# A change to a kernel

A Trainium2 kernel in raw Bass. Each change is traced through the code before it is run; then its result is given, and at the end why.

## The inputs

From the reference program:

~~~python
D_MODEL = 1024
BATCH = 1
SEQ = 512
DEPTH = 2
CHUNK = 64
N_MIXERS = 2
N_A_LAYERS = (DEPTH + 1) // 2
N_B_LAYERS = DEPTH // 2
SGU_CHUNK = 2 * CHUNK
SGU_HALF = D_MODEL
SGU_GROUPS = 16
SGU_GROUP_DIM = SGU_HALF // SGU_GROUPS
RWKV_HEAD_DIM = 64
RWKV_HEADS = D_MODEL // RWKV_HEAD_DIM
DECAY_LORA = 64
AAA_LORA = 64
GATE_LORA = 160
GN_EPS = 64e-5
N_SHIFT_MIX = 6
FFN_DIM = 2816
CONV_WIDTH = 3
RMS_EPS = 1e-6
GRID_W = 64
NORM_EPS = 1e-6
NA_HEADS = 8
NA_HEAD_DIM = 64
NA_WIDTH = NA_HEADS * NA_HEAD_DIM
NA_KH_MAX = 8
NA_KW = 16
SSD_D_INNER = D_MODEL
SSD_HEAD_DIM = 64
SSD_HEADS = SSD_D_INNER // SSD_HEAD_DIM
SSD_GROUPS = 4
SSD_STATE = 128
SSD_CONV = 4
SSD_CHUNK = 128
SSD_CONV_DIM = SSD_D_INNER + 2 * SSD_GROUPS * SSD_STATE
DT_MIN = 0.001
DT_MAX = 0.1
EVEN_SPLITS = [NA_WIDTH, 2 * NA_WIDTH, 3 * NA_WIDTH,
               3 * NA_WIDTH + SSD_D_INNER,
               3 * NA_WIDTH + SSD_D_INNER + SSD_CONV_DIM]
EVEN_MIX_WIDTH = NA_WIDTH + SSD_D_INNER
def setup_inputs(seed=0):
    out = dict(first_inputs(seed))
    for name, value in second_inputs(seed + 1).items():
        if name != "x":
            out[name + "_2"] = value
    return out
def setup_inputs(seed=0):
    import zlib
    import numpy as np
    out = dict(_drawn_inputs(seed))
    spreads = {}
    factors = {'sgu_g_v': 3.076,
     'rwkv_w1': 8.0,
     'rwkv_w2': 8.0,
     'rwkv_a1': 8.0,
     'rwkv_a2': 8.0,
     'rwkv_ln_b': 4.823,
     'na_q_norm_2': 8.0,
     'na_k_norm_2': 8.0,
     'na_rel_bias_2': 8.0,
     'ssd_conv_b_2': 5.096,
     'ssd_D_2': 7.26,
     'ssd_out_norm_2': 3.558,
     'odd_mix_norm_2': 8.0,
     'gqa_q_norm_2': 8.0,
     'gqa_k_norm_2': 8.0,
     'ffn_norm_2': 3.324}
    for name, (base, spread) in spreads.items():
        noise = np.random.default_rng([zlib.crc32(name.encode()), seed]).standard_normal(out[name].shape)
        drawn = base * np.exp(spread * noise) if base else spread * noise
        out[name] = __import__('jax').numpy.asarray(drawn.astype(out[name].dtype))
    for name, factor in factors.items():
        out[name] = (out[name] * factor).astype(out[name].dtype)
    return out
~~~

## The kernel

This version passes the check below. Parts that the changes do not touch are left out, as marked.

~~~python
from contextlib import ExitStack, contextmanager
import numpy as np
import concourse.bass as bass
from concourse import mybir
F32 = mybir.dt.float32
F32R = mybir.dt.float32r
ACT = mybir.ActivationFunctionType
ALU = mybir.AluOpType
AX = mybir.AxisListType.X
P = 128
T = 512
D = 1024
KD = D // P
CH = 128
NCH = T // CH
# ... lines 16 to 18 left out
BLOCK = 32
NH = 16
# ... lines 21 to 40 left out
def build(nc, dram, out):
    with ExitStack() as whole:
# ... lines 43 to 66 left out
        psum = whole.enter_context(nc.psum_tensor("psum", [P, 8, T], F32))
# ... lines 68 to 74 left out
        unit_low = whole.enter_context(nc.semaphore("unit_low"))
# ... lines 76 to 108 left out
        def con(name, width=P, off=0, rows_=P):
            a = CONST_AT[name] + off
            return const[0:rows_, a:a + width]
        def col(name, i=0, n=1, rows_=slice(0, P)):
            a = VECTOR_AT[name] + i
            if isinstance(i, int):
                return vec[rows_, a:a + n]
            return vec[rows_, bass.ds(a, n)]
# ... lines 117 to 132 left out
        class Stream:
            def __init__(self, name):
                self.name, self.w = name, dram[name]
                self.parts = PARTS[self.w.shape[2] // P]
                self.units = self.w.shape[0] * len(self.parts)
                self.first = first_unit[name]
                self.body = max(R, 2 * len(self.parts))
                self.groups = self.units // self.body
                self.unrolled = name in ("sgu_in", "even_in", "qkv")
                self.tiles = self.body // len(self.parts)
            def place(self, r):
                m, part = divmod(r, len(self.parts))
                k0, nk = self.parts[part]
                return m, k0, nk, part == len(self.parts) - 1
# ... lines 147 to 214 left out
        def products(pe, name, rhs, taken, ready=None, bank_free=None, after_first=None, after_unit=None, bank_of=None):
            st = Stream(name)
            def body(g):
                for r in range(st.body):
# ... lines 219 to 224 left out
                    elif k0 == 0:
                        if first and bank_free:
                            bank_free(m)
                        wait(pe, taken, g * st.tiles + (m + 1 - st.tiles))
# ... lines 229 to 253 left out
        def split_low(dve, st, g, r, ops=nc.vector):
            nk = st.place(r % st.body)[2]
            dve.wait_ge(unit_high, g * st.body + (st.first + r + 1))
            ops.tensor_tensor(ring_low[:, r % R, 0:nk * P], ring[:, r % R, 0:nk * P],
                                    high_r[:, r % HIGHS, 0:nk * P].bitcast(F32), ALU.subtract).then_inc(unit_low, 1)
# ... lines 259 to 301 left out
        def add_high(act, name, taken, inputs=None, handed=None, squares=None):
            tiles = Stream(name).tiles
            def read(g, m, done):
                act.wait_ge(taken, g * tiles + (m + 1))
# ... lines 306 to 309 left out
        def add_low(dve, name, taken, inputs=None, handed=None):
            tiles = Stream(name).tiles
            def add(g, m, done):
                done()
                x = tile_of(resid, g * tiles + m)
                nc.vector.tensor_tensor(x, psum[:, m, :], x, ALU.add).then_inc(taken, 1)
# ... lines 316 to 318 left out
        def sum_squares(pool, taken, squared, squares_summed, tiles=KD):
            for i in range(tiles):
                x, square = resid[:, i, :], arena[:, SQUARES + i % 2, :] if i else square_sum[:, :]
                pool.wait_ge(taken, i + 1)
# ... lines 323 to 485 left out
        class ToEven(Handed):
            def __init__(self):
                super().__init__(XH, XL, lambda i: col("even_in_g", i))
            def squares(self, act, i, m, totalled, gain_squared, gain_used):
# ... lines 490 to 493 left out
                nc.scalar.activation(square_sum[:, :] if first else arena[:, ZS + m % 2, :], tile_of(resid, i), ACT.Square,
                                     scale=col("final_g", i)).then_inc(gain_squared, 1)
            def sums(self, pool, taken, squared, summed, gain_squared, gain_used):
                for i in range(KD):
                    x, square = resid[:, i, :], arena[:, SQUARES + i % 2, :] if i else shrink[:, :]
                    pool.wait_ge(taken, i + 1)
# ... lines 500 to 510 left out
        def feed_forward(layer, out_name, out_rhs, out_inputs, out_ready=None, out_bank_free=None):
# ... lines 512 to 524 left out
            with phase("gain_ready", "gain_squared", "gain_used", "out_taken", "out_squared", "out_summed", "totalled", "guarded", "rooted", "inverted", "scaled", "biased",
# ... lines 526 to 530 left out
                def _(sp):
                    for name in (out_name, up, down):
                        load_stream(sp, name)
                    if last:
                        for m in range(KD):
                            sp.wait_ge(taken, m + 1)
# ... lines 537 to 561 left out
                def _(act):
# ... lines 563 to 565 left out
                    def read_conv(g, r, done):
# ... lines 567 to 570 left out
                        if r % 2:
                            act.wait_ge(conv_done, g * R + r)
                            nc.scalar.activation(rows[:, r // 2, :], work[:, r - 1, :], ACT.Silu).then_inc(gated, 1)
                    def read_gate(g, r, done):
                        if r % 2 == 0:
                            act.wait_ge(scaled, g * R + (r + 1))
                            wait(act, multiplied, g * 2 + (r // 2 + 1 - 2))
                            nc.scalar.activation(rows[:, r // 2, :], zs(r), ACT.Silu).then_inc(gated, 1)
# ... lines 579 to 587 left out
                def _(dve):
# ... lines 589 to 606 left out
                    def multiply(g, pair, value):
                        dve.wait_ge(gated, g * 2 + (pair + 1))
# ... lines 609 to 629 left out
        def sgu():
            XI, XR, U, YH, VT, MT, WC, V, VG, SQUARED, TOTAL = 0, 8, 16, 24, 32, 44, 52, 56, 58, 62, 63
# ... lines 632 to 634 left out
            wcv = span(WC, 4).rearrange("p (g t) -> p g t", g=NH)
# ... lines 636 to 645 left out
            with phase(*(f"x_loaded{i}" for i in range(KD)), "vec_loaded", "const_loaded", "ws_loaded", "squared", "added", "totalled",
# ... lines 647 to 649 left out
                    (block, *x_loaded, vec_loaded, const_loaded, ws_loaded, squared, added, totalled,
                     rooted, inverted, scaled, taken, v_squared, v_summed, gained, v_turned, v_kept,
                     v_totalled, v_guarded, v_rooted, v_inverted, v_scaled, v_scaled_pool, masked, mixed, kept_act,
                     kept_dve, y_turned, y_made, y_high, y_low, y_low_pool):
                def next_split(eng, split, n):
                    if n < TILES:
                        split(eng, st, n // R, n % R)
                    else:
                        split(eng, Stream(after), 0, n - TILES)
# ... lines 659 to 675 left out
                def _(pe):
                    def turn_v(j):
# ... lines 678 to 680 left out
                        for c in range(NCH):
                            tr = nc.tensor.transpose(psum[:, 5 + j % 2, c * P:(c + 1) * P], arena[:, VG + j % 2, c * P:(c + 1) * P], con("ident"))
# ... lines 683 to 689 stand in the diff
                        if pair >= 4:
                            kept(pe, pair - 4)
                        for g in (2 * pair, 2 * pair + 1):
                            nc.tensor.matmul(psum[:, 4 + pair % 4, g % 2 * 256:g % 2 * 256 + 256].rearrange("p (c f) -> p c f", c=NCH), wcv[:, g, :],
                                             vtv[:, :, g * HD:(g + 1) * HD], start=True, stop=True).then_inc(mixed, 1)
                    def turn_y(j):
# ... lines 696 to 702 left out
                        tr.then_inc(y_turned, 1)
# ... lines 704 to 723 left out
                    products(pe, name, two_parts(XI, XR), scaled, handed.ready(pe), after_unit=beside)
                @block.gpsimd
# ... lines 726 to 733 stand in the diff
                        nc.gpsimd.tensor_tensor(arena[:, SQUARED if i else TOTAL, :], home(i), home(i), ALU.mult).then_inc(v_squared, 1)
                        if i:
# ... lines 736 to 746 left out
                def _(act):
                    def gelu(n):
# ... lines 749 to 751 left out
                        nc.scalar.activation(home(n), zs(n), ACT.Gelu, bias=col("sgu_b", n + KD if n < KD else n - KD)).then_inc(taken, 1)
                        if n < KD:
                            act.wait_ge(taken, n + 1)
                            if n >= 2:
                                act.wait_ge(v_turned, n - 1)
                            nc.scalar.activation(arena[:, VG + n % 2, :], home(n), ACT.Copy, scale=col("sgu_gv", n)).then_inc(gained, 1)
# ... lines 758 to 762 left out
                    def keep_mixed(pair):
                        for g in (2 * pair, 2 * pair + 1):
                            act.wait_ge(mixed, 2 * pair + 2)
                            nc.scalar.activation(mtv[:, :, g * HD:(g + 1) * HD],
                                                 psum[:, 4 + pair % 4, g % 2 * 256:g % 2 * 256 + 256].rearrange("p (c f) -> p c f", c=NCH),
                                                 ACT.Identity, bias=col("sgu_bs", g)).then_inc(kept_act, 1)
# ... lines 769 to 812 left out
                def _(dve):
                    def scale(n):
                        dve.wait_ge(unit_done, st.first + n + 1)
                        if n >= 2:
                            dve.wait_ge(taken, n - 1)
                        nc.vector.tensor_tensor(zs(n), psum[:, n % 4, :], inverse[:, 0, :], ALU.mult).then_inc(scaled, 1)
                    def keep_mixed(pair):
                        for g in (2 * pair, 2 * pair + 1):
                            dve.wait_ge(mixed, 2 * pair + 2)
                            nc.vector.tensor_scalar(mtv[:, :, g * HD:(g + 1) * HD],
                                                    psum[:, 4 + pair % 4, g % 2 * 256:g % 2 * 256 + 256].rearrange("p (c f) -> p c f", c=NCH),
                                                    col("sgu_bs", g), None, ALU.add).then_inc(kept_dve, 1)
                    def make(j):
                        dve.wait_ge(y_turned, j + 1)
                        dve.wait_ge(taken, KD + j + 1)
# ... lines 828 to 883 left out
        def rwkv():
            XN, XX, MX, RR, KK, VV, WW, AA = (8 * i for i in range(8))
            UNITS, BLOCKS = 4 * NCH, P // BLOCK
# ... lines 887 to 889 left out
            g2_rest, r_k_heads, bonus_rows = work[:, 2, 0:256], work[:, 2, 256:512], work[:, 3, :]
            g2 = flat(rows[:, 0:2, :])
            HALF = 2 * CH
            def whole_of(s):
                return span(s, 8)
            def tile(slot):
                return arena[:, slot, :]
# ... lines 897 to 928 left out
            def changes(u):
                return u % 8 < 6
# ... lines 931 to 943 left out
            def read_key(i):
                return tile(KK + i if i < 4 else AA + i - 4)
# ... lines 946 to 972 left out
            def substitute(pool, b, steps):
                for n, t in enumerate(range(BLOCK - 1, 0, -1)):
                    w = BLOCK - t
                    part = square_sum[:, 0:t * w].rearrange("p (s w) -> p s w", w=w)
                    pool.wait_ge(steps, 2 * n + 2)
                    nc.gpsimd.tensor_tensor(part, lower[b][:, 0:t, t:t + 1].to_broadcast([P, t, w]),
                                            inv[b][:, t:t + 1, t:BLOCK].to_broadcast([P, t, w]), ALU.mult).then_inc(steps, 1)
                    pool.wait_ge(steps, 2 * n + 3)
                    nc.gpsimd.tensor_tensor(inv[b][:, 0:t, t:BLOCK], inv[b][:, 0:t, t:BLOCK], part, ALU.add).then_inc(steps, 1)
# ... lines 982 to 988 left out
            with phase("lw1_loaded", "w2_loaded", "a2_loaded", "ones_row",
# ... lines 990 to 1013 left out
                def _(sp):
# ... lines 1015 to 1020 left out
                    sp.wait_ge(spread_out, 8 * BLOCKS)
# ... lines 1022 to 1024 left out
                def _(pe):
# ... lines 1026 to 1067 left out
                    def spread_and_sum(i):
# ... lines 1069 to 1072 left out
                        if i == 4:
                            pe.wait_ge(diagonal_kept, 4 * BLOCKS)
                        if i:
                            pe.wait_ge(powered, i)
# ... lines 1077 to 1084 left out
                    def pair_of_units(n):
                        if n % 4 == 0:
                            pe.wait_ge(hats_done, n + 4)
                        if n % 4 >= 2:
# ... lines 1089 to 1094 stand in the diff
                                mm = nc.tensor.matmul(psum[:, 4 + 2 * (n % 2) + e, k * P:(k + 1) * P], lhs, rhs, start=True, stop=True)
# ... lines 1096 to 1102 stand in the diff
                            pe.wait_ge(masked, 4 * (u - 1) + 2 * step + 2)
                        for w, kind in enumerate(((N, RB), (AK, RK))[step]):
# ... lines 1105 to 1110 left out
                    def with_r(n):
# ... lines 1112 to 1117 left out
                        elif n < 6:
                            spread_and_sum(n - 2)
                        else:
                            pair_of_units(2 * n - 12)
                            pair_of_units(2 * n - 11)
# ... lines 1123 to 1134 stand in the diff
                            half, kp = divmod(n, 4)
                            pe.wait_ge(unit_low, st.first + n + 1)
# ... lines 1137 to 1154 left out
                    products(pe, "rwkv_k", two_parts(RR, VV), k_taken,
# ... lines 1156 to 1159 left out
                    def values(u, j, n=1):
                        c, _, i0 = place(u)
# ... lines 1162 to 1167 stand in the diff
                            pe.wait_ge(carried_kept, u)
                        for j in range(4):
# ... lines 1170 to 1172 left out
                    def corrections_in(u):
                        c, cs, i0 = place(u)
                        pe.wait_ge(masked, 4 * u + 3)
# ... lines 1176 to 1179 left out
                        if c:
                            pe.wait_ge(s_kept, 2 * changes_before(u - 1))
# ... lines 1182 to 1205 left out
                    def turn_keys(u):
                        c, cs, i0 = place(u)
                        if not changes(u):
                            return
                        if u:
                            pe.wait_ge(s_kept, 2 * changes_before(u))
                        else:
                            pe.wait_ge(masked, 4)
                        for w, slot in enumerate((AA, KK)):
# ... lines 1215 to 1218 left out
                    def bonus_sums(h):
                        pe.wait_ge(paired, KD)
# ... lines 1221 to 1228 stand in the diff
                                                bonus_rows[:, h * HALF + b * P:h * HALF + (b + 1) * P], con("ident"))
                    def gate(n):
                        if n == 0:
                            pe.wait_ge(g2_loaded, 16)
                            pe.wait_ge(masked, 4 * UNITS)
                        if n >= 4:
                            pe.wait_ge(g2_kept, n - 3)
                        nc.tensor.matmul(psum[:, n % 4, :], g2[:, n * P:(n + 1) * P], hidden_g, start=True, stop=False)
                    def gate_rest(m):
                        pe.wait_ge(rest_spread, 3)
                        for n in range(m, m + 4):
                            q = slice(n % 4 * 32, n % 4 * 32 + 32)
                            nc.tensor.matmul(psum[:, n % 4, :], g2_rest[q, n // 4 * P:(n // 4 + 1) * P], rows[q, 3, :],
                                             start=False, stop=True).then_inc(g2_done, 1)
                    def turn_output(i):
                        if i == 0:
                            pe.wait_ge(applied, 1)
                        if i == 3:
                            pe.wait_ge(y_kept, UNITS)
                        if i == 4:
                            pe.wait_ge(applied, 4)
                            pe.wait_ge(last_applied, 1)
                        if i >= 4:
                            pe.wait_ge(gated, i - 3)
                        for c in range(NCH):
                            tr = nc.tensor.transpose(psum[:, 4 + i % 4, c * P:(c + 1) * P], yt[:, c, i * P:(i + 1) * P], con("ident"))
                        tr.then_inc(y_turned, 1)
                    def output(u):
                        c, cs, i0 = place(u)
                        pe.wait_ge(round_kept, 3 * u + 3)
# ... lines 1259 to 1266 stand in the diff
                            if c and j % 2 == 0:
                                nc.tensor.matmul(psum[:, 7, j * HD:(j + 2) * HD], arena[:, RR + i0 + j // 2, cs],
                                                 state[:, i0 + j // 2, :], start=True, stop=False)
                            o = psum[:, 7, j * HD:(j + 1) * HD]
                            nc.tensor.matmul(o, kept(u, RB)[:, j, :], corrected[u % 2][:, j * HD:(j + 1) * HD],
# ... lines 1272 to 1277 stand in the diff
                            return
# ... lines 1279 to 1286 left out
                    for u in range(UNITS):
                        more = u + 1 < UNITS
# ... lines 1289 to 1294 left out
                        if more:
                            score(u + 1, 0)
                        else:
                            gate(0)
                            gate(1)
                        round_of(u, 0)
                        if more:
                            score(u + 1, 1)
                        else:
                            gate(2)
                        round_of(u, 1)
# ... lines 1306 to 1321 stand in the diff
                        turn_output(i)
                @block.scalar
                def _(act):
# ... lines 1325 to 1329 left out
                    def k_part_high(i):
                        act.wait_ge(k_mixed, i + 1)
                        nc.scalar.activation(rounded(RR)[:, i, :], tile(VV + i), ACT.Copy).then_inc(k_high, 1)
# ... lines 1333 to 1339 left out
                    def after_k(g, m, done):
                        n = 4 * g + m
                        done()
                        nc.scalar.activation(tile(KK + n), psum[:, m, :], ACT.Copy).then_inc(k_taken, 1)
# ... lines 1344 to 1348 left out
                        nc.scalar.activation(inverse[:, n % 2, :], tile(KK + n), ACT.Square, scale=col("k_k", n)).then_inc(squared, 1)
# ... lines 1350 to 1356 left out
                    def after_r(g, m, done):
                        n = 4 * g + m
                        done()
                        nc.scalar.activation(tile(RR + n), psum[:, m, :], ACT.Copy).then_inc(r_taken, 1)
# ... lines 1361 to 1363 left out
                        if n < 2:
                            for j in range(4 * n, 4 * n + 4):
# ... lines 1366 to 1369 left out
                                nc.scalar.activation(tile(AA + j), psum[:, 6 + j % 2, :], ACT.Sigmoid, bias=col("a0", j)).then_inc(a_kept, 1)
# ... lines 1371 to 1375 left out
                    def raise_powers(i):
# ... lines 1377 to 1384 left out
                        nc.scalar.activation(shrink[:, :], psum[:, 6, :], ACT.Exp, scale=-EXP_HALF).then_inc(powered, 1)
                    def keep_diagonal(n):
                        act.wait_ge(pair_scored, n + 1)
                        for b in range(BLOCKS):
                            to = diagonal[n // 4][quarter(b), 8 * (n % 4):8 * (n % 4) + 8, :]
                            src = psum[quarter(b), 4 + 2 * (n % 2):6 + 2 * (n % 2), :].rearrange("p e (k t) -> p e k t", k=4)
                            nc.scalar.activation(to.rearrange("p (k e) t -> p e k t", e=2), src[:, :, :, quarter(b)],
                                                 ACT.Copy).then_inc(diagonal_kept, 1)
# ... lines 1393 to 1403 left out
                    def spread(u):
# ... lines 1405 to 1410 left out
                        for b in range(BLOCKS):
# ... lines 1412 to 1414 left out
                    def after_v(g, m, done):
# ... lines 1416 to 1425 stand in the diff
                    split_and_read(act, "rwkv_v", split_high, after_v, early=values_out)
# ... lines 1427 to 1431 left out
                    def keep_keys(u):
                        if not changes(u):
# ... lines 1434 to 1439 left out
                    def keep_y(u):
                        c, _, i0 = place(u)
                        act.wait_ge(y_done, u + 1)
                        at = c * NH + 2 * i0
                        for j in range(4):
                            nc.scalar.activation(yt[:, c, (2 * i0 + j) * HD:(2 * i0 + j + 1) * HD], psum[:, 7, j * HD:(j + 1) * HD],
                                                 ACT.Copy, accum_out=mean[:, at + j:at + j + 1]).then_inc(y_summed, 1)
                        if u in (8, 9):
                            nc.scalar.activation(bonus_rows[:, (u - 8) * HALF:(u - 7) * HALF], psum[:, 7, HALF:2 * HALF], ACT.Copy)
                        if u in (10, 11):
                            for b in range(2):
                                to = bonus[:, (2 * (u - 10) + b) * NH:(2 * (u - 10) + b + 1) * NH]
                                src = psum[:, 7, HALF + b * P:HALF + (b + 1) * P].rearrange("p (q n) -> p q n", q=4)[:, :, 0:4]
                                nc.scalar.activation(to.rearrange("p (a q e) -> p q a e", a=2, q=4),
                                                     src.rearrange("p q (a e) -> p q a e", a=2), ACT.Copy)
                        act.wait_ge(y_summed, 4 * u + 4)
                        nc.scalar.activation(mean[:, at:at + 4], mean[:, at:at + 4], ACT.Copy, scale=-1.0 / HD).then_inc(y_mean, 1)
                        act.wait_ge(y_mean, u + 1)
                        for j in range(4):
                            x = psum[:, 7, j * HD:(j + 1) * HD]
                            sq = nc.scalar.activation(x, x, ACT.Square, bias=mean[:, at + j:at + j + 1],
                                                      accum_out=var[:, at + j:at + j + 1])
                        sq.then_inc(y_kept, 1)
# ... lines 1463 to 1466 left out
                    def keep_gate(m):
                        act.wait_ge(g2_done, m + 1)
                        nc.scalar.activation(tile(KK + m), psum[:, m % 4, :], ACT.Copy).then_inc(g2_kept, 1)
                    def output_high(i):
                        act.wait_ge(gated, i + 1)
                        nc.scalar.activation(rounded(XN)[:, i, :], tile(RR + i), ACT.Copy).then_inc(o_high, 1)
                    keep_carried(0)
                    for u in range(UNITS):
                        if u + 1 < UNITS:
                            spread(u + 1)
                        if u:
                            keep_y(u - 1)
                        keep_keys(u)
                        if u + 1 < UNITS:
# ... lines 1481 to 1483 left out
                        if u == 12:
                            for q in range(1, 4):
# ... lines 1486 to 1498 stand in the diff
                        output_high(i)
                @block.vector
                def _(dve):
                    nc.vector.tensor_scalar(own_share, col("mu", 2 * KD, KD), -1.0, 1.0, ALU.mult, ALU.add).then_inc(share_ready, 1)
                    dve.wait_ge(inverted, 1)
                    def k_rest(i):
                        dve.wait_ge(k_high, i + 1)
                        nc.vector.tensor_tensor(rounded(VV)[:, i, :], tile(VV + i), rounded(RR)[:, i, :].bitcast(F32),
                                                ALU.subtract).then_inc(k_low, 1)
                    def k_mix(i):
                        dve.wait_ge(k_shared, i + 1)
                        x = tile(VV + i)
                        nc.vector.scalar_tensor_tensor(out=x[:, 1:T], in0=tile(XN + i)[:, 0:T - 1], scalar=col("mu", 2 * KD + i), in1=x[:, 1:T],
                                                       op0=ALU.mult, op1=ALU.add).then_inc(k_mixed, 1)
                    for i in range(KD):
                        nc.vector.scalar_tensor_tensor(out=tile(XN + i), in0=resid[:, i, :], scalar=col("mix_g", 8 + i), in1=inverse[:, 0, :],
# ... lines 1515 to 1533 left out
                    def hats(i):
# ... lines 1535 to 1537 left out
                        nc.vector.scalar_tensor_tensor(out=kk, in0=k, scalar=col("k_k", i), in1=psum[:, 4 + i % 2, :],
                                                       op0=ALU.mult, op1=ALU.mult).then_inc(hat_steps, 1)
                        dve.wait_ge(hat_steps, 6 * i + 1)
                        dve.wait_ge(powered, i + 1)
                        nc.vector.scalar_tensor_tensor(out=whole_w(i), in0=kk, scalar=-1.0, in1=shrink_before,
                                                       op0=ALU.mult, op1=ALU.mult).then_inc(hat_steps, 1)
                        dve.wait_ge(hat_steps, 6 * i + 2)
                        nc.vector.scalar_tensor_tensor(out=shrink_before, in0=a, scalar=-1.0, in1=k,
                                                       op0=ALU.add, op1=ALU.mult).then_inc(hat_steps, 1)
                        dve.wait_ge(hat_steps, 6 * i + 3)
                        nc.vector.scalar_tensor_tensor(out=k, in0=shrink_before, scalar=col("k_a", i), in1=k,
                                                       op0=ALU.mult, op1=ALU.add).then_inc(hat_steps, 1)
                        nc.vector.tensor_tensor(a, a, kk, ALU.mult).then_inc(hat_steps, 1)
                        nc.vector.tensor_tensor(r, r, shrink[:, :], ALU.mult).then_inc(hat_steps, 1)
                        dve.wait_ge(hat_steps, 6 * i + 5)
# ... lines 1553 to 1566 left out
                    def mask(u, n):
                        kind = (N, RB, AK, RK)[n]
                        if u >= 2 and kind in (RB, AK):
                            dve.wait_ge(y_done, u - 1)
                        if u and kind == N:
                            dve.wait_ge(carried_done, u)
                        dve.wait_ge(scored, 2 * u + n // 2 + 1)
                        bank = score_bank(u, n // 2)
                        by = con("block_low") if kind == N else con("lt") if kind == AK else con("le")
                        at = n % 2 * 2 * P
                        nc.vector.tensor_tensor(kept(u, kind).rearrange("p (i e) t -> p e i t", e=2),
                                                psum[:, bank:bank + 2, at:at + 2 * P].rearrange("p e (i t) -> p e i t", t=P),
                                                by.unsqueeze(1).unsqueeze(1).to_broadcast([P, 2, 2, P]),
                                                ALU.mult).then_inc(masked, 1)
                    def during_v(g, m, done):
                        n = 4 * g + m
                        if n == 0:
                            dve.wait_ge(r_taken, KD)
                            dve.wait_ge(diagonal_kept, 4 * BLOCKS)
# ... lines 1586 to 1596 stand in the diff
                    split_and_read(dve, "rwkv_r", split_low, during_r)
                    split_and_read(dve, "rwkv_v", split_low, during_v)
# ... lines 1599 to 1604 left out
                    def keep_round(u, n):
                        dve.wait_ge(round_done, 3 * u + n + 1)
                        if n == 0:
                            dve.wait_ge(first_kept, u + 1)
                        if n == 2 and u >= 2:
                            dve.wait_ge(y_done, u - 1)
                        to = (second, third, corrected[u % 2])[n]
                        at = 4 * HD * (n % 2)
                        nc.vector.tensor_tensor(to, psum[:, 5, at:at + 4 * HD], first, ALU.add).then_inc(round_kept, 1)
                    def keep_state(u):
                        if not changes(u):
# ... lines 1616 to 1618 left out
                        for e in range(2):
                            ps, f = slice(e * HD, (e + 1) * HD), slice(e * HD, (e + 1) * HD)
                            s0 = state[ps, i0:i0 + 2, f]
# ... lines 1622 to 1630 stand in the diff
                        dve.wait_ge(y_kept, kept_units)
                        x = by_heads(var, n)
                        nc.vector.tensor_scalar(x, x, 1.0 / HD, 64e-5, ALU.mult, ALU.add).then_inc(var_ready, 1)
                    def invert(n):
                        dve.wait_ge(y_rooted, n + 1)
                        x = by_heads(var, n)
# ... lines 1637 to 1642 stand in the diff
                                                ALU.subtract).then_inc(o_low_last, 1)
                    dve.wait_ge(unit_done, v_end)
# ... lines 1645 to 1647 left out
                    for u in range(UNITS):
                        more = u + 1 < UNITS
                        keep_z(u)
                        keep_first(u)
                        if u:
                            keep_state(u - 1)
# ... lines 1654 to 1659 stand in the diff
                        keep_round(u, 1)
# ... lines 1661 to 1674 stand in the diff
                                                     (ln_w_of(4), ALU.mult), (v_of(4), ALU.add))):
                        if n:
                            dve.wait_ge(normed_dve, n)
                        if n == 2:
                            dve.wait_ge(post_loaded, 16)
# ... lines 1680 to 1693 stand in the diff
                    pool.wait_ge(ones_row, 1)
                    for i in range(ON_POOL):
                        pool.wait_ge(k_high, i + 1)
                        nc.gpsimd.tensor_tensor(rounded(VV)[:, i, :], tile(VV + i), rounded(RR)[:, i, :].bitcast(F32),
# ... lines 1698 to 1703 left out
                    def part(high, low, mixed, high_done, low_done):
# ... lines 1705 to 1711 left out
                    part(MX, WW, r_mixed, r_high, r_low)
                    pool.wait_ge(unit_done, r_first)
                    part(VV, XN, v_mixed, v_high, v_low)
# ... lines 1715 to 1724 left out
                    for i in range(KD):
                        nc.gpsimd.tensor_tensor(read_key(i), tile(RR + i), tile(KK + i), ALU.mult).then_inc(paired, 1)
                    done = [0]
                    def whiten(n):
# ... lines 1729 to 1732 left out
                        for to, with_, op in ((y, spread_over(mean, n), ALU.add), (y, spread_over(var, n), ALU.mult),
# ... lines 1734 to 1736 left out
                            wait(pool, normed_pool, done[0])
                            nc.gpsimd.tensor_tensor(to, to, with_, op).then_inc(normed_pool, 1)
# ... lines 1739 to 1754 stand in the diff
                                                ALU.subtract).then_inc(o_low_first, 1)
            parts = two_parts(XN, RR)
            feed_forward(1, "rwkv_o", parts, None,
                         lambda pe: lambda k: pe.wait_ge(o_low_first, k + 1) if k < 4 else pe.wait_ge(o_low_last, k - 3),
                         lambda pe: lambda m: pe.wait_ge(g2_kept, 5 + m))
        def load_bias(sp, h):
# ... lines 1761 to 1765 left out
        def even():
# ... lines 1767 to 1769 left out
            st = Stream(name)
# ... lines 1771 to 1788 left out
            HEADS, UNITS, GW = NH, 2 * NH, 4 * HD
            def dtx(u):
                return span(20, 4)[:, (u % 8) * 256:(u % 8 + 1) * 256].rearrange("p (c f) -> p c f", c=NCH)
            def masked(grp, back):
# ... lines 1793 to 1833 left out
            with phase("silu_done", "normed", "dt_turned", "dt_kept", "abs_done", "exp_done", "ln_done", "gains_done", "dt_ready",
# ... lines 1835 to 1884 left out
                def _(pe):
# ... lines 1886 to 2059 left out
                    def turn_y(j):
                        if j == 0:
                            pe.wait_ge(added, HEADS)
                        else:
                            pe.wait_ge(gated, j)
                        for c in range(NCH):
                            tr = nc.tensor.transpose(psum[:, 5, c * P:(c + 1) * P], xt[:, c, j * P:(j + 1) * P], con("ident"))
                        tr.then_inc(y_turned, 1)
# ... lines 2068 to 2071 left out
                    def spread_gated(i):
                        pe.wait_ge(gate_inverted, 2 if i >= 6 else 1)
                        if i == 0:
                            pe.wait_ge(scaled, TILES)
                            pe.wait_ge(gated, KD)
# ... lines 2077 to 2140 left out
                def _(act):
# ... lines 2142 to 2231 left out
                    def square_gated(j):
                        act.wait_ge(gated, j + 1)
# ... lines 2234 to 2236 left out
                    def beside(n):
                        if n == 1:
                            act.wait_ge(cleared_before, 1)
                        if n == 3:
# ... lines 2241 to 2244 left out
                            nc.scalar.activation(small[:, 0:32], col("A_log", 0, 32), ACT.Exp).then_inc(gains_done, 1)
# ... lines 2246 to 2306 left out
                def _(dve):
# ... lines 2308 to 2318 left out
                    def scale(g, m, done):
# ... lines 2320 to 2323 left out
                        if n == GATES:
                            dve.wait_ge(inside_done, UNITS)
# ... lines 2326 to 2341 left out
                    def mask(grp):
                        dve.wait_ge(bc_done, grp + 1)
                        for back in range(2):
                            nc.vector.tensor_tensor(by_chunk(masked(grp, back)), by_chunk(psum[:, 4, :]),
                                                    con("ge" if back else "le").unsqueeze(1).to_broadcast([P, NCH, P]),
                                                    ALU.mult).then_inc(bc_kept, 1)
                    def carry(grp, which):
                        for k in which:
                            new, old = state_after[k], state_after[k - 1]
# ... lines 2351 to 2362 left out
                            nc.vector.tensor_tensor(new, psum[:, 4 + k % 2, :], new, ALU.add).then_inc(state_kept, 1)
# ... lines 2364 to 2379 left out
                    def scan_unit(u):
# ... lines 2381 to 2383 left out
                        nc.vector.tensor_tensor(work[:, u % 4, :], work[:, u % 4, :], masked(u // 8, u % 2), ALU.mult).then_inc(weighted, 1)
# ... lines 2385 to 2443 left out
                    def gate(j):
                        dve.wait_ge(y_turned, j + 1)
                        dve.wait_ge(silu_done, 16 + j + 1)
                        nc.vector.tensor_tensor(arena[:, Z + j, :], psum[:, 5, :], arena[:, Z + j, :], ALU.mult).then_inc(gated, 1)
# ... lines 2448 to 2598 left out
        def gqa():
# ... lines 2600 to 2628 left out
            with phase("rope_loaded", "squared", "gathered", "head_rooted", "head_inverted", "head_spread", "head_scaled", "rotated",
# ... lines 2630 to 2647 left out
                def _(pe):
# ... lines 2649 to 2652 left out
                    def gather(s):
                        part, i, count = in_part(s)
# ... lines 2655 to 2661 left out
                    def spread(s):
                        part, i, _ = in_part(s)
                        pe.wait_ge(head_inverted, part + 1)
# ... lines 2665 to 2743 left out
                def _(act):
# ... lines 2745 to 2749 left out
                    def heads(part):
                        act.wait_ge(gathered, FIRST if part == 0 else VALUES)
                        nc.scalar.activation(rows[:, part, :], psum[:, 4, :], ACT.Ln, bias=con("eps", 1), scale=1.0 / HD).then_inc(head_rooted, 1)
                        act.wait_ge(head_rooted, part + 1)
                        nc.scalar.activation(rows[:, part, :], rows[:, part, :], ACT.Exp, scale=-0.5).then_inc(head_inverted, 1)
# ... lines 2755 to 2938 left out
def layouts(a):
# ... lines 2940 to 2991 left out
    vectors = dict(
# ... lines 2993 to 2995 left out
        ln_b=cols(a["rwkv_ln_b"]),
# ... lines 2997 to 3018 left out
~~~

## The check

Each version is built for the chip and then run in the instruction-level simulator with its race detector on. The run must end, and the outputs must be finite and agree with the reference within bounds. A version can fail by a data race, a semaphore race, a deadlock, NaN or inf, wrong values, a read of memory that it has not written, or a refusal by the build. The simulator fills memory that was never written with NaN and refuses most reads of bytes that still belong to an earlier tile. The race detector takes semaphore waits and drains, with what follows from them, as order. Queue order serves between TensorE's matmuls and transposes, except in the row-tile case below; on another engine it does not order a compute instruction's write after an earlier compute instruction's read, whatever the distance. It also counts as data races, when nothing orders them, two engines on one PSUM bank and 32-partition quadrant, reads included; two matmuls from different row tiles of one tiling mode into one bank and quadrant; and two Pool instructions in which different Q7 cores both read or both write the same 16 partitions, the cores being counted from each operand's start partition. A wait on an engine's compute instruction covers its earlier compute instructions. Most reads of SBUF or PSUM bytes last written under another tensor's name are refused, padding included.

## Change 1, to the kernel above

~~~diff
--- before.py
+++ after.py
@@ -683,7 +683,7 @@
                         tr.then_inc(v_turned, 1)
                     def mix(pair):
                         if pair == 0:
-                            pe.wait_ge(masked, 1)
+                            pe.wait_ge(masked, 4)
                             pe.wait_ge(v_kept, KD)
                             pe.wait_ge(v_scaled, 2)
                             pe.wait_ge(v_scaled_pool, 2)
@@ -726,8 +726,11 @@
                 def _(pool):
                     pool.wait_ge(ws_loaded, 16)
                     pool.wait_ge(const_loaded, 16)
-                    nc.gpsimd.tensor_tensor(wcv, wcv, con("le").unsqueeze(1).to_broadcast([P, NH, P]), ALU.mult).then_inc(masked, 1)
+                    pool.wait_ge(taken, 1)
                     for i in range(KD):
+                        if i < 4:
+                            part = wcv[:, 4 * i:4 * i + 4, :]
+                            nc.gpsimd.tensor_tensor(part, part, con("le").unsqueeze(1).to_broadcast([P, 4, P]), ALU.mult).then_inc(masked, 1)
                         pool.wait_ge(taken, i + 1)
                         if i >= 2:
                             pool.wait_ge(v_summed, i - 1)
@@ -1089,6 +1092,8 @@
                             pe.wait_ge(diagonal_kept, BLOCKS * (n - 1))
                         if n % 4 == 1:
                             pe.wait_ge(powered, n + 3)
+                        if n in (4, 5):
+                            pe.wait_ge(masked, 2 * (n - 3))
                         for k in range(4):
                             for e in range(2):
                                 lhs, rhs = score_operands(2 * n + k // 2, 2 * (k % 2) + e, N)
@@ -1096,7 +1101,9 @@
                         mm.then_inc(pair_scored, 1)
                     def score(u, step):
                         if u == 0:
-                            pe.wait_ge(diagonal_kept, 8 * BLOCKS)
+                            pe.wait_ge(diagonal_kept, 4 * BLOCKS)
+                            pe.wait_ge(hat_steps, 6 * (KD - 1) + 1)
+                            pe.wait_ge(powered, KD)
                         elif u == 1:
                             pe.wait_ge(v_taken, 8)
                         else:
@@ -1123,12 +1130,12 @@
                     def with_v(n):
                         if n < 4:
                             spread_and_sum(n + 4)
-                        elif n < 6:
-                            pair_of_units(2 * n - 4)
-                            pair_of_units(2 * n - 3)
-                        elif n == 6:
+                        elif n == 4:
                             score(0, 0)
                             score(0, 1)
+                        elif n < 7:
+                            pair_of_units(2 * n - 6)
+                            pair_of_units(2 * n - 5)
                     def token_products(name, x):
                         st = Stream(name)
                         for n in range(st.units):
@@ -1162,6 +1169,8 @@
                         f = (2 * i0 + j) * HD
                         return vt[:, c, f:f + n * HD]
                     def carry(u):
+                        if u == 0:
+                            pe.wait_ge(diagonal_kept, 8 * BLOCKS)
                         pe.wait_ge(masked, 4 * u + 1 if u else 2)
                         pe.wait_ge(spread_out, BLOCKS * (u + 1))
                         if u:
@@ -1221,8 +1230,9 @@
                         pe.wait_ge(post_loaded, 16)
                         for i in range(KD):
                             q = i % 4
-                            nc.tensor.matmul(psum[q * 32:(q + 1) * 32, 7, HALF:2 * HALF], r_k_heads[:, i * 32:(i + 1) * 32],
-                                             read_key(i)[:, h * HALF:(h + 1) * HALF], start=(i < 4), stop=(i >= 4))
+                            mm = nc.tensor.matmul(psum[q * 32:(q + 1) * 32, 7, HALF:2 * HALF], r_k_heads[:, i * 32:(i + 1) * 32],
+                                                  read_key(i)[:, h * HALF:(h + 1) * HALF], start=(i < 4), stop=(i >= 4))
+                        return mm
                     def turn_bonus(h):
                         for b in range(2):
                             nc.tensor.transpose(psum[:, 7, HALF + b * P:HALF + (b + 1) * P],
@@ -1259,8 +1269,6 @@
                         pe.wait_ge(masked, 4 * u + 4)
                         if u:
                             pe.wait_ge(y_kept, u)
-                        if u in (8, 9):
-                            bonus_sums(u - 8)
                         if u in (10, 11):
                             turn_bonus(u - 10)
                         for j in range(4):
@@ -1272,6 +1280,8 @@
                                              start=(c == 0), stop=False)
                             mm = nc.tensor.matmul(o, kept(u, RK)[:, j, :], values(u, j), start=False,
                                                   stop=(c == 0 or j % 2 == 1))
+                        if u in (8, 9):
+                            mm = bonus_sums(u - 8)
                         mm.then_inc(y_done, 1)
                     def change(u):
                         if not changes(u):
@@ -1306,16 +1316,19 @@
                         if not more:
                             gate(3)
                         turn_keys(u)
-                        if more and not changes(u):
+                        if not more:
+                            gate_rest(0)
+                        elif not changes(u):
                             carry(u + 1)
                         round_of(u, 2)
                         if more and changes(u):
                             carry(u + 1)
                     output(UNITS - 1)
-                    gate_rest(0)
-                    for i in range(4):
+                    for i in range(3):
                         turn_output(i)
-                    for n in range(4, KD):
+                    gate(4)
+                    turn_output(3)
+                    for n in range(5, KD):
                         gate(n)
                     gate_rest(4)
                     for i in range(4, KD):
@@ -1416,10 +1429,10 @@
                         n = 4 * g + m
                         if n < 4:
                             raise_powers(n + 4)
-                        elif n < 6:
-                            keep_diagonal(2 * n - 4)
-                            keep_diagonal(2 * n - 3)
-                        elif n == 6:
+                        elif 5 <= n < 7:
+                            keep_diagonal(2 * n - 6)
+                            keep_diagonal(2 * n - 5)
+                        elif n == 7:
                             spread(0)
                     split_and_read(act, "rwkv_k", split_high, after_k)
                     split_and_read(act, "rwkv_r", split_high, after_r)
@@ -1486,13 +1499,14 @@
                                 nc.scalar.activation(rows[q * 32:(q + 1) * 32, 3, :], hidden_g_rest, ACT.Copy).then_inc(rest_spread, 1)
                         if u == 14:
                             split_high(act, Stream("rwkv_o"), 0, 0)
-                    keep_y(UNITS - 1)
                     for m in range(4):
                         keep_gate(m)
+                    keep_y(UNITS - 1)
+                    output_high(0)
                     root(4)
+                    for i in range(1, 4):
+                        output_high(i)
                     split_high(act, Stream("rwkv_o"), 0, 1)
-                    for i in range(4):
-                        output_high(i)
                     for m in range(4, KD):
                         keep_gate(m)
                     for i in range(4, KD):
@@ -1586,11 +1600,12 @@
                             turn_in(0).then_inc(turned_in, 1)
                         if n < 4:
                             hats(n + 4)
+                        if n == 4:
+                            for k in range(4):
+                                mask(0, k)
                         if n == 6:
                             dve.wait_ge(diagonal_kept, 8 * BLOCKS)
                             turn_in(1).then_inc(turned_in, 1)
-                            for k in range(4):
-                                mask(0, k)
                             dve.wait_ge(steps0, SUBSTITUTED)
                             turn_back(0).then_inc(turned_back, 1)
                     split_and_read(dve, "rwkv_k", split_low, during_k)
@@ -1622,9 +1637,9 @@
                             new = psum[ps, 6, 0:2 * P].rearrange("p (i f) -> p i f", i=2)[:, :, f]
                             sc = scl[ps, i0:i0 + 2, c:c + 1].to_broadcast([HD, 2, HD])
                             if c:
-                                nc.vector.tensor_tensor(s0, new, s0, ALU.add).then_inc(s_added, 1)
+                                nc.vector.tensor_tensor(new, new, s0, ALU.add).then_inc(s_added, 1)
                                 dve.wait_ge(s_added, 2 * additions_before(u) + e + 1)
-                                nc.vector.tensor_tensor(s0, s0, sc, ALU.mult).then_inc(s_kept, 1)
+                                nc.vector.tensor_tensor(s0, new, sc, ALU.mult).then_inc(s_kept, 1)
                             else:
                                 nc.vector.tensor_tensor(s0, new, sc, ALU.mult).then_inc(s_kept, 1)
                     def variance(n, kept_units):
@@ -1637,6 +1652,11 @@
                         nc.vector.reciprocal(x, x).then_inc(y_inverted, 1)
                         if n == 4:
                             dve.wait_ge(y_inverted, 5)
+                    def gate_output(i):
+                        dve.wait_ge(y_turned, i + 1)
+                        dve.wait_ge(g2_kept, i + 1)
+                        nc.vector.scalar_tensor_tensor(out=tile(RR + i), in0=psum[:, 4 + i % 4, :], scalar=col("ln_b", i), in1=tile(KK + i),
+                                                       op0=ALU.add, op1=ALU.mult).then_inc(gated, 1)
                     def output_low(i):
                         dve.wait_ge(o_high, i + 1)
                         nc.vector.tensor_tensor(rounded(RR)[:, i, :], tile(RR + i), rounded(XN)[:, i, :].bitcast(F32),
@@ -1654,6 +1674,7 @@
                         keep_round(u, 0)
                         if u == UNITS - 1:
                             invert(3)
+                            split_low(dve, Stream("rwkv_o"), 0, 0)
                         if more:
                             mask(u + 1, 0)
                             mask(u + 1, 1)
@@ -1661,14 +1682,16 @@
                         if more:
                             mask(u + 1, 2)
                             mask(u + 1, 3)
+                        keep_round(u, 2)
                         if u == 5:
                             dve.wait_ge(steps1, SUBSTITUTED)
                             turn_back(1).then_inc(turned_back, 1)
-                        keep_round(u, 2)
                         if u in (8, 10, 12, 14):
                             variance((u - 8) // 2, u)
                         if u in (9, 11, 13):
                             invert((u - 9) // 2)
+                    for i in range(3):
+                        gate_output(i)
                     variance(4, UNITS)
                     invert(4)
                     for n, (with_, op) in enumerate(((spread_over(mean, 4), ALU.add), (spread_over(var, 4), ALU.mult),
@@ -1680,14 +1703,12 @@
                         if n == 3:
                             dve.wait_ge(last_bonus, 1)
                         nc.vector.tensor_tensor(y_of(4), y_of(4), with_, op).then_inc(last_applied if n == 3 else normed_dve, 1)
-                    for i in range(KD):
-                        dve.wait_ge(y_turned, i + 1)
-                        dve.wait_ge(g2_kept, i + 1)
-                        nc.vector.scalar_tensor_tensor(out=tile(RR + i), in0=psum[:, 4 + i % 4, :], scalar=col("ln_b", i), in1=tile(KK + i),
-                                                       op0=ALU.add, op1=ALU.mult).then_inc(gated, 1)
+                    for i in range(3, KD):
+                        gate_output(i)
                         if i > 4:
                             output_low(i - 1)
                     output_low(KD - 1)
+                    split_low(dve, Stream("rwkv_o"), 0, 1)
                 @block.gpsimd
                 def _(pool):
                     nc.gpsimd.memset(rows[HD:HD + 1, 0, :], 1.0).then_inc(ones_row, 1)
@@ -1739,16 +1760,12 @@
                             done[0] += 1
                         pool.wait_ge(normed_pool, done[0])
                         nc.gpsimd.tensor_tensor(y, y, v, ALU.add).then_inc(applied, 1)
-                    def weights_low(r):
-                        split_low(pool, Stream("rwkv_o"), 0, r, nc.gpsimd)
                     whiten(0)
                     whiten(1)
                     whiten(2)
-                    weights_low(0)
                     whiten(3)
                     pool.wait_ge(y_done, UNITS)
                     nc.gpsimd.tensor_tensor(v_of(4), v_of(4), spread_over(bonus, 4), ALU.mult).then_inc(last_bonus, 1)
-                    weights_low(1)
                     for i in range(4):
                         pool.wait_ge(o_high, i + 1)
                         nc.gpsimd.tensor_tensor(rounded(RR)[:, i, :], tile(RR + i), rounded(XN)[:, i, :].bitcast(F32),
~~~

### Trace

1. Hunks in diff order.
- sgu PE `mix`: `masked` 1 becomes 4. sgu Pool: one mask over `wcv` becomes four over `wcv[:, 4*i:4*i+4, :]`, after `taken` 1.
- `pair_of_units`: n = 4, 5 wait `masked` 2, 4 (banks 4-7).
- `score(0)`: `diagonal_kept` 32 becomes 16, plus `hat_steps` 43 and `powered` 8.
- `with_v`: scores of unit 0 at n = 4, pairs 4-7 at n = 5, 6. `carry(0)` gains `diagonal_kept` 32.
- `bonus_sums` returns its matmul and moves behind the unit's output matmuls (bank 7).
- PE tail: `gate_rest(0)` before `round_of(15, 2)`; `gate(4)` before `turn_output(3)`.
- ACT: `keep_diagonal(4..7)` at n = 5, 6; `spread(0)` at n = 7; tail reordered.
- DVE: `mask(0, k)` at n = 4; `keep_state` adds in PSUM bank 6; `gate_output` split out, 0-2 early; `split_low` of rwkv_o units 0, 1 comes over from Pool; `keep_round(5, 2)` before `turn_back(1)`.
- Pool: `weights_low` removed.

2. sgu masks. At i = 0..3 the parts cover groups 0-3, 4-7, 8-11, 12-15, all 16, and `masked` ends at 4. The only printed reader is `mix`, which waits for 4. The Pool's waits before i = 3, `taken` 3 and `v_summed` 1 among them, do not need `mix`. All operands start at partition 0, so each Q7 core keeps its own 16 partitions. Closed by `pe.wait_ge(masked, 4)`.

3. Can `score(0)` overwrite banks 4-7 too early? Earlier readers are `keep_diagonal(0..3)`, `hats(6)` and `hats(7)` on `psum[:, 4 + i % 2, :]`, and `raise_powers` on banks 6 and 7. `diagonal_kept` 16 covers pairs 0-3 (BLOCKS = 4 each). `hat_steps` 6*7+1 = 43 is the first instruction of `hats(7)`, the one that reads bank 5; `hats(6)` is earlier on the same engine and so covered. `powered` 8 covers the last `shrink` read. Unit 0's operands come from early hats, already behind the pairs' wait `hats_done` n + 4. The tail of `hats` is left out; the printed later steps use SBUF only.

4. Pairs 4-7 against the masks. `score_bank` is left out. Pair 4 (banks 4, 5) waits `masked` 2, meaning both step-0 masks have read; pair 5 (6, 7) waits 4. With step 0 in banks 4, 5 and step 1 in 6, 7 this is exact. Pair 6 waits `diagonal_kept` 4*5 = 20, pair 4 kept; pair 7 waits 24. Pair 4 still waits `hats_done` 8, pair 5 `powered` 8.

5. Does the early mask write `kept(0, kind)` over live data? Its address is left out. The hat operands of units 8-15 stay live until those units' own scores, long after `kept(0)` exists in either order, so `kept` cannot lie on them. A share with `diagonal[1]` cannot be excluded from the printed lines, nor is there a line that suggests it.

6. Deadlock in the v stage? DVE n = 4 waits for `scored` from PE `with_v(4)`, which waits for `hats(7)` and `powered` 8, both from n = 3. PE n = 5 waits `masked` 2 and 4, from DVE n = 4. ACT n = 5, 6 waits for the pairs of PE n = 5, 6. DVE n = 6 waits `diagonal_kept` 32 from ACT n = 6. Is DVE n allowed to wait for ACT of the same n? `hats(n + 4)` at n < 4 already waits `powered` n + 5 from ACT's same n, so the alignment holds. ACT n = 7 `spread(0)` needs `turned_back` from DVE n = 6. No cycle appears.

7. `carry(0)`: with the score's 32 gone, later bank users need pairs 6, 7 evacuated. The added `pe.wait_ge(diagonal_kept, 8 * BLOCKS)` gives that, and the masks' reads are covered because pair 5 waited `masked` 4 earlier in the PE queue.

8. `bonus_sums` after the outputs. Output j writes columns 64j..64j+63 of bank 7, bonus columns 256-511. The Trainium skill's PSUM page says a starting matmul clears the written bits of the whole bank in its quadrants, leaving data. By then the unit's output groups are complete, so nothing is lost. Bonus i = 0..3 starts quadrants 0..3, i = 4..7 accumulates in the same quadrants. The increment of `y_done` is on the returned last matmul, and matmuls finish in program order. `keep_y` reads both halves after `y_done`; `y_kept` follows the copy to `bonus_rows`, and unit 9 waits for it. K is 128 rows throughout, so no second row tile enters.

9. `keep_state`: `new` is fp32 PSUM as output and as one input, `s0` is SBUF; one PSUM tensor input each, legal on VectorE. The multiply waits `s_added` before it reads `new` and overwrites `s0`. The value (new + s0)*sc is unchanged. The second read keeps bank 6 busy longer. Does PE reuse it on `s_added` alone? `turn_keys(u)` waits `s_kept` 2*changes_before(u) ahead of each later `change`, and `s_kept` follows the read. Closed for the printed user; the body of `change` is left out.

10. PE tail. `gate(0..3)` wait `masked` 64 and fill banks 0-3; `gate_rest(0)` needs `rest_spread` 3, produced by ACT at u = 12. Each row tile q writes its own bank n % 4. ACT then does `keep_gate(0..3)` into KK+0..3. PE's old readers there are `bonus_sums` (units 8, 9), scores and `turn_keys`, all earlier in the PE queue than the `g2_done` it waits for. `gate(4)` on bank 0 waits `g2_kept` 1.

11. Wait cycle in the tail? PE: `output(15)`, `turn_output(0..2)` (needs `applied` 1), `gate(4)`, `turn_output(3)` (needs `y_kept` 16). ACT: `keep_gate(0..3)`, `keep_y(15)`, `output_high(0)` (`gated` 1), `root(4)`. DVE: `gate_output(0..2)` need `y_turned` 3 and `g2_kept` 3, available without ACT passing `keep_gate(2)`; then `variance(4)` needs `y_kept` 16, `invert(4)` needs `root(4)`. `output_high(3)` needs `gated` 4, after the last whitening, which needs Pool's `last_bonus` only. It drains.

12. Does early `output_high` (XN) hit data the last whitening reads? `turn_output(1..7)` already ran beside `output_high(0)`, so `yt` is not in XN. For `vt`: token products run half by half (`divmod(n, 4)`) over the v parts that `part(VV, XN, ...)` makes. Evacuating half 0 into XN would destroy input for half 1, so `vt` is elsewhere. `gate_output(0..2)` writes RR+0..2 after `y_turned`, behind all output matmuls. `col("ln_b")` is in the vector table, and `g2_done` is behind PE's `post_loaded` wait anyway.

13. `gated` counts 1..8 in order: 0-2, then 3-7. `output_low` runs 4, 5, 6 in the loop and 7 after; Pool keeps 0-3. Counts match `o_low_first`/`o_low_last`.

14. `split_low` on DVE: unit 0 waits `unit_high` from ACT at u = 14, unit 1 from ACT after `output_high(3)`; both reachable. The ring slot is free by `dve.wait_ge(unit_done, v_end)`. `unit_low` gets units 0 and 1 from DVE in order, removing a second incrementer here. At u = 5 the swapped `keep_round` frees PE earlier and `turn_back(1)` is consumed only by the second half.

15. Weighing. No fault follows from the printed lines. The riskiest new access is unit 0's score into banks 4-7 before pairs 4-7, closed by `hat_steps` 43, `powered` 8 and `masked` 2/4. What stays open is placement: `score_bank`, `kept` against `diagonal[1]`, and hidden users of bank 6. A pass is the forecast, with a data race as the likeliest miss.

Verdict before the run: it passes the check (chance of passing: 80 in 100).

### Result

The version passed the check. It also gave the right result on a Trainium2 chip.

## Why change 1 passed

A near version failed with a semaphore race:

~~~text
SemaphoreRace: DVE (I-9186) increments semaphore 123:unit_low from 126 to 127 and is not ordered after PE (I-7634)'s wait for it >= 126, which can be met by Pool (I-7406) (incremented it to 126) and also by this update: on hardware the wait may pass after either.
~~~

From that version to this one:

~~~diff
--- before.py
+++ after.py
@@ -1709,4 +1709,5 @@
                             output_low(i - 1)
                     output_low(KD - 1)
+                    split_low(dve, Stream("rwkv_o"), 0, 1)
                 @block.gpsimd
                 def _(pool):
@@ -1770,5 +1771,4 @@
                         nc.gpsimd.tensor_tensor(rounded(RR)[:, i, :], tile(RR + i), rounded(XN)[:, i, :].bitcast(F32),
                                                 ALU.subtract).then_inc(o_low_first, 1)
-                    split_low(pool, Stream("rwkv_o"), 0, 1, nc.gpsimd)
             parts = two_parts(XN, RR)
             feed_forward(1, "rwkv_o", parts, None,
~~~

The change could most easily have broken at the handover of `unit_low`. PE waits on that one count, so an engine change in the middle of it needs the new incrementer's update ordered after PE's wait or after the old incrementer's updates that the wait counted. The line that keeps it right is `split_low(dve, Stream("rwkv_o"), 0, 1)` after `output_low(KD - 1)`: both early splits of `rwkv_o` now come from DVE, in its program order, and Pool's are gone.

The near version left `split_low(pool, Stream("rwkv_o"), 0, 1, nc.gpsimd)` behind Pool's loop that increments `o_low_first`. The message names the result: PE waits for 126, Pool (I-7406) brings the count there, and DVE (I-9186) raises it to 127 without being ordered after that wait or after Pool's increment. Either update could be the one that satisfies PE, so low parts might be read before Pool writes them. The rule is the message's.

The kernel before change 1 also split on Pool, but `weights_low(1)` stood before the `o_low_first` loop. PE's later waits on `o_low_first` cover earlier Pool work, by the check's rule. Likely that, through feed-forward waits left out here, ordered DVE's next increment; behind the loop nothing covers it.

The trace in hindsight. Step 14 decided it: `unit_low` gets units 0 and 1 from DVE in order, "removing a second incrementer here". It did not say that leaving unit 1 on Pool would race, and step 15 named the score banks as riskiest instead.

Step 11 is false twice, harmlessly. "available without ACT passing `keep_gate(2)`": `gate_output(2)` waits `g2_kept` 3, which is exactly `keep_gate(2)`. "needs Pool's `last_bonus` only": the last whitening also waits `post_loaded` 16 and, through `invert(4)`, `y_rooted` 5.

Step 8's "Output j writes columns 64j..64j+63" is also inexact, harmlessly: when `c` is not 0, the state matmul of an even j writes `j * HD:(j + 2) * HD`, 128 columns, still below the bonus columns.

Steps 4 and 5 rested on `score_bank` and `kept`, left out; step 9 on the body of `change`; step 12 guessed where `yt` and `vt` lie. The pass settles these doubts for the simulator.

To carry over. When work that increments a shared counting semaphore moves between engines or past a signal, check that each update is ordered after the waits that a different engine's update could also meet, or after the increments that those waits counted; increments kept on one engine in order avoided it here.
